# A change to a kernel

A Trainium2 kernel in raw Bass. Each change is traced through the code before it is run; then its result is given, and at the end why.

## The inputs

From the reference program:

~~~python
D_MODEL = 1024
BATCH = 1
SEQ = 512
DEPTH = 2
CHUNK = 64
HEAD_DIM = 64
MIX_WIDTH = D_MODEL
N_HEADS_TOTAL = MIX_WIDTH // HEAD_DIM
SWA_HEADS = N_HEADS_TOTAL // 2
SWA_KV_HEADS = SWA_HEADS // 4
FOX_HEADS = N_HEADS_TOTAL // 4
MLSTM_HEADS = N_HEADS_TOTAL - SWA_HEADS - FOX_HEADS
SWA_Q = SWA_HEADS * HEAD_DIM
SWA_KV = SWA_KV_HEADS * HEAD_DIM
FOX_W = FOX_HEADS * HEAD_DIM
MLSTM_W = MLSTM_HEADS * HEAD_DIM
IN_WIDTH = SWA_Q + 2 * SWA_KV + 3 * FOX_W + FOX_HEADS + 4 * MLSTM_W + 2 * MLSTM_HEADS
WINDOW = 128
WIN_CHUNKS = WINDOW // CHUNK
QBLK = 128
D_FF = 4 * D_MODEL
ROPE_THETA = 10000.0
EPS = 1e-6
SB_HEADS = 4
MLA_HEADS = 4
RWKV_HEADS = 8
SB_WIDTH = SB_HEADS * HEAD_DIM
MLA_WIDTH = MLA_HEADS * HEAD_DIM
RWKV_WIDTH = RWKV_HEADS * HEAD_DIM
MIX_WIDTH_2 = SB_WIDTH + MLA_WIDTH + RWKV_WIDTH
MLA_Q_LORA = 192
MLA_KV_LORA = 128
MLA_NOPE_DIM = 64
MLA_ROPE_DIM = 32
MLA_V_DIM = HEAD_DIM
RWKV_DECAY_LORA = 64
RWKV_AAA_LORA = 64
RWKV_GATE_LORA = 128
def setup_inputs(seed=0):
    out = dict(first_inputs(seed))
    for name, value in second_inputs(seed + 1).items():
        if name != "x":
            out[name + "_2"] = value
    return out
def setup_inputs(seed=0):
    import zlib
    import numpy as np
    out = dict(_drawn_inputs(seed))
    spreads = {}
    factors = {'norm1': 2.889,
     'swa_q_norm': 8.0,
     'swa_k_norm': 8.0,
     'swa_sinks': 8.0,
     'fox_q_norm': 8.0,
     'fox_k_norm': 8.0,
     'mlstm_i_bias': 64.0,
     'mlstm_out_norm': 6.944,
     'mla_q_norm_2': 8.0,
     'mla_kv_norm_2': 8.0,
     'rwkv_w2_2': 4.65,
     'rwkv_a0_2': 7.136,
     'rwkv_gn_g_2': 8.0,
     'rwkv_gn_b_2': 21.49,
     'ffn_conv_b_2': 8.0}
    for name, (base, spread) in spreads.items():
        noise = np.random.default_rng([zlib.crc32(name.encode()), seed]).standard_normal(out[name].shape)
        drawn = base * np.exp(spread * noise) if base else spread * noise
        out[name] = __import__('jax').numpy.asarray(drawn.astype(out[name].dtype))
    for name, factor in factors.items():
        out[name] = (out[name] * factor).astype(out[name].dtype)
    return out
~~~

## The kernel

This version passes the check below. Parts that the changes do not touch are left out, as marked.

~~~python
import numpy as np
import concourse.bass as bass
from concourse import mybir
from collections import namedtuple
from contextlib import ExitStack
NEG = -1.0e30
EPS = 1e-6
A_QK, A_G = 1664, 2572
ALPHA = 4 ** 0.25
CW = {}
def _lay(table, names):
    at = 0
# ... lines 13 to 111 left out
def first_group(l):
    return l * GROUPS_A if l < 2 else 2 * GROUPS_A + (l - 2) * GROUPS_B
def split_plan():
    slot, prev, at_start = [], [], []
# ... lines 116 to 124 left out
        first = []
        if i in (first_group(0) + 11, first_group(1) + 11):
            ring, turn = [1, 2, 0], 0
        elif i in (first_group(2) + 4, first_group(3) + 4):
            ring, turn = [0, 1], 0
        elif i in (first_group(2) + 12, first_group(3) + 12):
# ... lines 131 to 157 left out
    def chunk(key, i, ng):
        nonlocal value
        for g in range(ng):
            if g < ng - 1:
                value += 1
            else:
                for b in range(4):
                    value += 1
                    full[key, b] = value
            used[i + g] = value
        return i + ng
# ... lines 169 to 196 left out
    def __call__(self, key, by=1):
        self[key] = self.get(key, 0) + by
        return self[key]
def turns(*strands):
    strands = list(strands)
    while strands:
        for g in list(strands):
            if next(g, "end") == "end":
                strands.remove(g)
# ... lines 206 to 216 left out
def program(nc, ap):
# ... lines 218 to 220 left out
    with ctx:
        def sb(name, w, dt=f32):
# ... lines 223 to 237 left out
        LN, L2 = two("LN", 2560, "L2", 2048)
        SM = sb("SM", 1400)
        RAW = sb("RAW", 4096)
        HA, H2 = two("HA", 8192, "H2", 8192)
        SC, SPL = two("SC", 12288, "SPL", 12288)
        R, U = two("R", 12288, "Uu", 10240)
# ... lines 244 to 251 left out
        used_at, full_at = product_plan()
# ... lines 253 to 264 left out
        def last(a, n):
            return a.unsqueeze(2).to_broadcast([a.shape[0], a.shape[1], n])
        def v3(a, n):
            return a.rearrange("p (a b) -> p a b", a=n)
        def h4(a):
            return a.rearrange("p (h s) -> p h s", h=4)
        def bank(i, w=512):
            return psum[:, i * 512:i * 512 + w]
        def raw(i):
            return RAW[:, (i % 2) * 2048:(i % 2) * 2048 + stream[i][1]]
        def slot(i):
            if slot_of[i] == 3:
                return U[:, 7168:9216], L2[:, 0:2048]
            o = slot_of[i] * 4096
            return SPL[:, o:o + 2048], SPL[:, o + 2048:o + 4096]
        def Xt(t):
            return X[:, t * 1024:(t + 1) * 1024]
        def Xh(h, t):
            return X[:, t * 1024 + h * 512:t * 1024 + (h + 1) * 512]
        def h2(k):
            return H2[:, k * 1024:k * 1024 + 512], H2[:, k * 1024 + 512:k * 1024 + 1024]
        def u2(i):
            o = (i % 10) * 1024
            return U[:, o:o + 512], U[:, o + 512:o + 1024]
        norm_at = [R[:, 2048:3072], R[:, 3072:4096], R[:, 10240:11264], R[:, 11264:12288]]
        part, stats = SM[:, 1336:1344], SM[:, 1304:1352]
        tl = [R[:, 10240 + i * 512:10752 + i * 512] for i in range(4)]
        sets = ([0, 1, 2, 3], [4, 5, 6, 7])
        rms = [SM[:, 1344 + 4 * t:1348 + 4 * t] for t in range(4)]
        roots = SM[:, 1344:1360].rearrange("p (t i) -> p t i", t=4)[:, :, 1]
# ... lines 295 to 301 stand in the diff
        sm_next = 0
# ... lines 303 to 322 left out
        class Unit(namedtuple("Unit", "nh per k0 k1 score val dst sink fq fb n")):
            def blocks(self):
                return (self.k1 - self.k0) // 128
            def scores(self, i):
                b = 2 * i
                ps = psum[:, b * 512:b * 512 + 1024].rearrange("p (h k) -> p h k", h=self.nh)
                return ps[:, :, self.k0:self.k1]
# ... lines 330 to 336 stand in the diff
                rows = slice(64 * (i // 2), 64 * (i // 2) + 64)
                return QT[rows, 2 * p + i % 2, n * 128:(n + 1) * 128], QT[rows, 4, n * 128 - 128 + k0:n * 128 + 128]
            def val(i, b):
# ... lines 340 to 360 stand in the diff
                    SM[:, 1280 + 16 * i:1296 + 16 * i])
        ZT = R[:, 9216:11648].rearrange("p (t c) -> p t c", t=4)
        YB = SC[:, 8192:12288].rearrange("p (t c) -> p t c", t=4)
# ... lines 364 to 374 left out
        UB = [SC[:, 8192 + b * 1024 + 256:8192 + b * 1024 + 769] for b in range(4)]
# ... lines 376 to 378 left out
        def mla(n, m):
            K = (n + 1) * 128
            y0 = 256 + 128 * m
# ... lines 382 to 388 stand in the diff
            o, m = (i - 2) * 2048, 1336 + 16 * (i - 2)
# ... lines 390 to 435 left out
        def tensor(pe):
# ... lines 437 to 441 left out
            def mm(out, l_, r_, start=True, stop=True):
                return pe.matmul(out, l_, r_, start=start, stop=stop)
            def tr(out, i):
                return pe.transpose(out, i, C("ident"))
            def bank_free(b):
                if b in free:
                    pe.wait_ge(*free.pop(b))
            def done_mm(ins):
                ins.then_inc(s.mm, 1)
                at["mm"] += 1
                return at["mm"]
# ... lines 453 to 470 left out
            def from_h2(k):
                pe.wait_ge(s.hl, at["h2"] + k + 1)
                return h2(k)
# ... lines 474 to 532 left out
            def turned_y(src, chunks, banks):
                for c, b in zip(chunks, banks):
# ... lines 535 to 573 stand in the diff
                return (s.ea, n("ea")) if b % 2 else (s.ev, n("ev"))
            def by_add(b):
                return s.xadd, n("xadd")
            def gates(l):
                i = at["group"]
                at["group"] += 1
                hi, lo = slot(i)
                pe.wait_ge(s.lo, i + 1)
# ... lines 582 to 597 left out
            def dense(l, key, acts, kt=(4, 4), tiles=False):
                chunk((*key, 0), len(kt), acts, "T", sets[0], kt=kt, freed=by_add)
                if tiles:
                    by_tiles((*key, 1), acts, sets[1], kt, by_add)
                else:
                    chunk((*key, 1), len(kt), acts, "T", sets[1], kt=kt, freed=by_add)
            def attend(i, u):
# ... lines 605 to 614 left out
                for h in (0, 2, 1, 3) if u.sink is not None else range(u.nh):
                    l_, r_ = u.score(h)
                    ins = pe.matmul(ps[:, h, :], l_, r_, start=u.sink is None, stop=u.sink is not None,
                                    skip_group_check=True)
# ... lines 619 to 621 left out
                yield
# ... lines 623 to 629 stand in the diff
                for g in range(0, len(blocks), 4):
                    b = (b0, b1)[(g // 4) % 2]
                    if g >= 8:
                        if (g // 4) % 2 == 0:
                            pe.wait_ge(s.at_pa[i], n(("at_pa", i)))
                        else:
                            pe.wait_ge(s.at_pv[i], n(("at_pv", i)))
# ... lines 637 to 640 left out
                ng = -(-len(blocks) // 4)
                pe.wait_ge(s.at_pa[i], n(("at_pa", i)))
# ... lines 643 to 653 stand in the diff
            def strand(i, units, lag=0):
                for _ in range(lag):
                    yield
                for u in units:
                    while u.fq is not None and "fox" not in flags:
                        yield
                    while u.fq is None and u.sink is None and "mla" not in flags:
                        yield
                    yield from attend(i, u)
                flags["at", i] = True
# ... lines 664 to 786 left out
            def stick():
                for h in range(4):
# ... lines 789 to 801 left out
                    for kt in range(4):
                        W = 512 - kt * 128
# ... lines 804 to 808 left out
# ... lines 809 to 815 stand in the diff
# ... lines 816 to 1024 left out
            def post(l, t):
# ... lines 1026 to 1033 left out
                for c in range(4):
                    for g, ch in ((0, 0), (1, 1), (0, 1), (1, 0)):
                        i = 2 * t + ch
                        if i:
                            gs = slice(64 * g, 64 * g + 64)
                            Z0 = rk["XN"][(i - 1) // 2][gs, 256 * ((i - 1) % 2) + c * 64:256 * ((i - 1) % 2) + c * 64 + 64]
                            ins = mm(bank(b + g)[64 * ch:64 * ch + 64, c * 64:(c + 1) * 64],
# ... lines 1041 to 1048 stand in the diff
                    pe.wait_ge(s.po_a, 4 * l + t + 1)
# ... lines 1050 to 1052 left out
            def joint(l):
                while ("states", 3) not in flags:
                    yield
# ... lines 1056 to 1065 stand in the diff
                    i = at["group"]
                    at["group"] += 1
                    hi, lo = slot(i)
                    pe.wait_ge(s.lo, i + 1)
                    for k in range(4):
                        ah, al = of_h2(4 * g + k, False)
                        wh, wl = hi[:, k * 512:(k + 1) * 512], lo[:, k * 512:(k + 1) * 512]
# ... lines 1073 to 1098 left out
            for l in range(2):
# ... lines 1100 to 1106 left out
                if l == 0:
# ... lines 1108 to 1121 stand in the diff
                        chunk((l, "up", p, q), 2, of_h2, "F", sets[q], freed=lambda b: (s.fra, n("fra")))
# ... lines 1123 to 1127 left out
            for l in range(2):
# ... lines 1129 to 1145 left out
                turns(latent(l), stick_, strand(2, UNITS_B[2]), strand(3, UNITS_B[3]), features(l),
                      *[prep(l, t) for t in range(4)], scan(l), *[post(l, t) for t in range(4)], joint(l))
# ... lines 1148 to 1154 stand in the diff
                n_up = (4, 4, 3)
                for p in range(3):
                    for q in range(n_up[p]):
                        chunk((2 + l, "up", p, q), 2, of_h2, "F", sets[(4 * p + q) % 2],
                              freed=lambda b: (s.fba, n("fba")) if b < 2 else (s.fbv, n("fbv")))
# ... lines 1160 to 1164 left out
        def vector(v):
# ... lines 1166 to 1169 left out
            def own(ins):
                ins.then_inc(s.v_own, 1)
                v.wait_ge(s.v_own, n("own"))
            def tt(out, a, b, o):
                return v.tensor_tensor(out, a, b, o)
# ... lines 1175 to 1191 left out
            def low_part(j):
                hi, lo = slot(j)
                w = stream[j][1]
                v.wait_ge(s.hi, j + 1)
                tt(lo[:, 0:w], raw(j), hi[:, 0:w].bitcast(f32), ALU.subtract).then_inc(s.lo, 1)
                at["split"] = j + 1
            def low_parts():
                for j in splits_at[at["group"]]:
                    if j >= at["split"]:
                        low_part(j)
                at["group"] += 1
            def low_y(chunks, banks):
                for c, b in zip(chunks, banks):
# ... lines 1205 to 1221 stand in the diff
                def evict(b):
                    if b % 2 == 0:
# ... lines 1224 to 1233 stand in the diff
                low_part(first_group(2 + l) + 12)
            def joint(l):
# ... lines 1236 to 1242 stand in the diff
                    v.wait_ge(s.hh, n("hh"))
                    if gain:
                        stt(lo, bank(c), gain(c), hi.bitcast(f32), ALU.mult, ALU.subtract).then_inc(s.hl, 1)
                    else:
                        tt(lo, bank(c), hi.bitcast(f32), ALU.subtract).then_inc(s.hl, 1)
            def rms_tile(k, t, squares):
                ss, rs, tmp, sq = (rms[t][:, i:i + 1] for i in range(4))
                yield
                v.wait_ge(s.sq, squares)
                own(tt(ss, part[:, 2 * t:2 * t + 1], part[:, 2 * t + 1:2 * t + 2], ALU.add))
                ts(ss, ss, 1.0 / 1024, EPS, ALU.mult, ALU.add).then_inc(s.ss, 1)
                yield
                v.wait_ge(s.rs, 4 * k + t + 1)
                own(newton(rs, ss, tmp))
                tt(sq, rs, rs, ALU.mult).then_inc(s.nr, 1)
# ... lines 1258 to 1358 left out
            def attend(i, u):
# ... lines 1360 to 1374 left out
                elif u.fq is not None:
                    own(tt(ms, mx, u.fq, ALU.add))
                    tt(ms, u.fq, ms, ALU.subtract).then_inc(s.at_n[i], 1)
# ... lines 1378 to 1380 left out
                yield
# ... lines 1382 to 1389 stand in the diff
                    m = min(4, count - g)
                    if (g // 4) % 2:
                        v.wait_ge(s.at_t[i], k)
# ... lines 1393 to 1401 stand in the diff
                for u in units:
                    while u.fq is not None and "fox" not in flags:
                        yield
                    while u.fq is None and u.sink is None and "mla" not in flags:
                        yield
                    yield from attend(i, u)
                    yield
                flags["at", i] = True
            def head(l):
                g0, g1, g2, lfF, ig, lfM, F = (sm_at[x] for x in ("g0", "g1", "g2", "lfF", "ig", "lfM", "F"))
                v.wait_ge(s.par, 16 * (l + 1))
                tt(v3(g0, 4), Z[:, :, 2560:2572], mid(par(PA, P, "gb"), 4), ALU.add).then_inc(s.hd, 1)
# ... lines 1414 to 1428 left out
            def mlstm(l):
# ... lines 1430 to 1512 left out
                for u in range(2):
# ... lines 1514 to 1545 left out
                    tt(HC, NU[:, :, 0:64], last(den, 64), ALU.mult).then_inc(s.ml_x, 1)
# ... lines 1547 to 1551 left out
                    own(newton(rsh, ssh, tmh))
# ... lines 1553 to 1560 stand in the diff
                    if idx % 2 == 0:
                        v.wait_ge(s.qt, k)
# ... lines 1563 to 1569 stand in the diff
                yield
# ... lines 1571 to 1579 left out
                tt(ZT[:, :, 0:192], ZT[:, :, 0:192], last(rs[:, 0:4], 192), ALU.mult).then_inc(s.lt, 1)
                yield
                tt(ZT[:, :, 192:320], ZT[:, :, 192:320], last(rs[:, 4:8], 128), ALU.mult).then_inc(s.lt, 1)
            def stick():
                for h in range(4):
                    for kt in range(4):
                        o, W = off[kt], 512 - kt * 128
                        k = n("st_s")
                        if kt % 2 == 0:
# ... lines 1589 to 1601 stand in the diff
                        t_ = tm[:, off[kt]:off[kt] + W]
                        v.wait_ge(s.st_c, n("st_c"))
                        tt(t_, zs[:, off[kt]:off[kt] + W], bank(kt, W), ALU.subtract).then_inc(s.st_d, 1)
                        v.wait_ge(s.st_d, n("st_d"))
                        ins = tt(t_[:, 0:128], t_[:, 0:128], C("sbadd"), ALU.add)
                        if kt == 3:
# ... lines 1608 to 1614 stand in the diff
                flags["sb"] = True
            def latent(l):
# ... lines 1617 to 1799 left out
            for l in range(2):
# ... lines 1801 to 1819 left out
                while beside:
                    one_turn(beside)
# ... lines 1822 to 1830 stand in the diff
                v.wait_ge(s.nr, 4 * n["norms"])
                for p in range(4):
                    for q in range(2):
                        chunk(2)
                        for b in range(4):
# ... lines 1836 to 1838 left out
                            tt(T, T, T, ALU.mult).then_inc(s.fv, 1)
                            v.wait_ge(s.uh, n("uh"))
                            tt(u2(i)[1], T, u2(i)[0].bitcast(f32), ALU.subtract).then_inc(s.ul, 1)
                    left = dense((l, "down", p), norm="rms" if p == 3 and l == 0 else None, scaled=True)
            for l in range(2):
# ... lines 1844 to 1851 left out
                def shifted(c, b, ub, k):
                    v.wait_ge(s.ea, 20 + 24 * l + k)
                    stt(F_[:, c, :], bank(b), omu(l, c), ub[:, 0:512], ALU.mult, ALU.add).then_inc(s.ev, 1)
                for b in range(2):
                    shifted(12 + b, b, UM[b], 7 + b)
                stick_ = stick()
# ... lines 1858 to 1864 stand in the diff
                turns(latent(l), stick_, strand(2, UNITS_B[2]), strand(3, UNITS_B[3]), features(l),
                      *[prep(l, t) for t in range(4)], scan(l), *[post(l, t) for t in range(4)], first_split_b(l),
# ... lines 1867 to 1872 left out
                UP = [SM[:, 0:514], SM[:, 514:1028]]
# ... lines 1874 to 1892 left out
        def scalar(a):
# ... lines 1894 to 1897 left out
            def act(out, in_, f, bias=None, scale=1.0, acc=None):
                if acc is not None:
                    if bias is not None:
                        return a.activation(out, in_, f, scale=scale, bias=bias, accum_out=acc)
                    return a.activation(out, in_, f, scale=scale, accum_out=acc)
                if bias is not None:
                    return a.activation(out, in_, f, scale=scale, bias=bias)
                return a.activation(out, in_, f, scale=scale)
            def own(ins):
                ins.then_inc(s.a_own, 1)
                a.wait_ge(s.a_own, n("own"))
# ... lines 1909 to 1924 left out
            def high_parts():
                for j in splits_at[at["group"]]:
                    if j >= at["split"]:
                        high_part(j)
                at["group"] += 1
            def high_y(chunks, banks):
                for c, b in zip(chunks, banks):
                    a.wait_ge(s.ht, n("ht"))
                    act(h2(c)[0], bank(b), ACT.Copy).then_inc(s.hh, 1)
            def first_split(l):
                while ("at", 2) not in flags:
                    yield
                a.wait_ge(s.at_y[2], len(UNITS_A[2]) * (l + 1))
                high_part(first_group(l) + 11)
            def first_split_b(l):
# ... lines 1940 to 1942 left out
                high_part(first_group(2 + l) + 12)
# ... lines 1944 to 1962 stand in the diff
                def evict(b):
                    if b % 2:
                        a.wait_ge(s.mm, full_at[key, b])
                        act(dst(b), bank(banks[b], w), ACT.Copy).then_inc(s.ea, 1)
                        n("ea")
                return evict
            def transposed(gain=None):
                for c in range(8):
                    a.wait_ge(s.ht, n("ht"))
                    act(h2(c)[0], bank(c), ACT.Copy, scale=gain(c) if gain else 1.0).then_inc(s.hh, 1)
            def square(h, t):
                act(norm_at[t][:, h * 512:(h + 1) * 512], Xh(h, t), ACT.Square,
                    acc=part[:, 2 * t + h:2 * t + h + 1]).then_inc(s.sq, 1)
            def rms_tile(k, t, x=None):
                ss, rs, tmp = (rms[t][:, i:i + 1] for i in range(3))
                if x:
                    a.wait_ge(s.xadd, x)
                    square(1, t)
                    yield
                a.wait_ge(s.ss, 4 * k + t + 1)
                rsqrt0(rs, ss, tmp).then_inc(s.rs, 1)
                yield
            def ln_tile(k, t):
                mv, rs, tmp = (SM[:, 1360 + 8 * t + i:1360 + 8 * t + i + w] for i, w in ((0, 2), (3, 1), (5, 1)))
                a.wait_ge(s.ln_m, 4 * k + t + 1)
                own(act(tmp, mv[:, 1:2], ACT.Ln, bias=C("eps", 1, 2)))
                act(rs, tmp, ACT.Exp, scale=-0.5).then_inc(s.ln_r, 1)
            def dense(norm=None):
                strands = []
                k = 0
                if norm == "rms":
                    k = n("norms") - 1
                elif norm == "ln":
                    k = n("lns") - 1
                for h in range(2):
                    def add(b, h=h):
                        x = n("xadd")
                        if norm == "rms" and h == 0:
                            a.wait_ge(s.xadd, x)
                            square(h, b)
                        if norm == "ln" and h == 1:
                            ln_tile(k, b)
                        if norm == "rms" and h == 1:
                            strands.append(rms_tile(k, b, x))
                        if b < 3:
                            one_turn(strands)
                    chunk(2, add, norm == "ln" and h == 1)
                return strands
            def qk_norm(l):
                sm = SM[:, 1000:1216]
                for t in (0, 2, 1, 3):
# ... lines 2014 to 2020 left out
                    act(base[:, 0:1024], Z[:, t, 0:1024], ACT.Square).then_inc(s.n_sq, 1)
# ... lines 2022 to 2038 left out
            def attend(i, u):
# ... lines 2040 to 2049 left out
                for h in range(u.nh):
# ... lines 2051 to 2056 stand in the diff
                    m = min(4, count - g)
                    if (g // 4) % 2 == 0:
                        a.wait_ge(s.at_t[i], k)
# ... lines 2060 to 2065 stand in the diff
                for u in units:
                    while u.fq is not None and "fox" not in flags:
                        yield
                    while u.fq is None and u.sink is None and "mla" not in flags:
                        yield
                    yield from attend(i, u)
                    yield
                flags["at", i] = True
# ... lines 2074 to 2153 left out
            def stick():
                for h in range(4):
                    for kt in range(4):
                        o, W = off[kt], 512 - kt * 128
                        k = n("st_s")
                        if kt % 2:
# ... lines 2160 to 2166 stand in the diff
                    own(act(tm, tm, ACT.Exp, scale=-1.0))
# ... lines 2168 to 2236 left out
            def prep(l, t):
                XN, T1, LT = (rk[x][t] for x in ("XN", "T1", "LT"))
                b0, b1 = 2 * t, 2 * t + 1
                W, U = of_tile(KKv, t), of_tile(kF, t)
# ... lines 2241 to 2300 left out
            for l in range(2):
# ... lines 2302 to 2330 left out
                    one_turn(beside)
# ... lines 2332 to 2340 stand in the diff
                for p in range(4):
                    for q in range(2):
                        chunk(2)
                        for b in range(4):
                            i = p * 8 + q * 4 + b
                            T = tl[i % 4]
                            a.wait_ge(s.mm, full_at[(l, "up", p, q), b])
                            act(T, bank(sets[q][b]), ACT.Relu).then_inc(s.fra, 1)
                            if i >= 10:
                                a.wait_ge(s.mm, full_at[(l, "down", (i - 10) // 8, 1), 3])
                            a.wait_ge(s.fv, n("fv"))
                            act(u2(i)[0], T, ACT.Copy).then_inc(s.uh, 1)
                    left = dense("rms" if p == 3 and l == 0 else None)
            for l in range(2):
# ... lines 2355 to 2363 left out
                def mu_part(key, c, b, ub):
                    a.wait_ge(s.mm, full_at[key])
                    act(ub[:, 1:513], bank(b), ACT.Copy, scale=par(PS, PSM, f"mu_{l}", c, c + 1)).then_inc(s.ea, 1)
                    n("ea")
                for b in range(2):
                    mu_part((2 + l, "mixed", b), 12 + b, b, UM[b])
                for t in range(4):
                    a.wait_ge(s.mm, full_at[2 + l, "mixed", 2 + t])
                    act(ZT[:, t, 352:608], bank(2 + t, 256), ACT.Copy).then_inc(s.ea, 1)
                    n("ea")
                stick_ = stick()
                for c in range(3):
# ... lines 2376 to 2382 stand in the diff
                turns(latent(l), stick_, strand(2, UNITS_B[2]), strand(3, UNITS_B[3]), features(l),
# ... lines 2384 to 2389 left out
                UP = [SM[:, 0:514], SM[:, 514:1028]]
# ... lines 2391 to 2412 left out
        def gpsimd(g):
            n = Tally()
            flags = {}
            def own(ins):
                ins.then_inc(s.g_own, 1)
                g.wait_ge(s.g_own, n("own"))
            def tt(out, a, b, o):
                return g.tensor_tensor(out, a, b, o)
# ... lines 2421 to 2476 left out
            def idle(k, flag):
                for _ in range(k):
                    yield
                flags[flag] = True
# ... lines 2481 to 2487 stand in the diff
                yield
# ... lines 2489 to 2565 left out
                fence()
# ... lines 2567 to 2573 stand in the diff
            def whole(k):
# ... lines 2575 to 2725 left out
~~~

## The check

Each version is built for the chip and then run in the instruction-level simulator with its race detector on. The run must end, and the outputs must be finite and agree with the reference within bounds. A version can fail by a data race, a semaphore race, a deadlock, NaN or inf, wrong values, a read of memory that it has not written, or a refusal by the build. The simulator fills memory that was never written with NaN and refuses most reads of bytes that still belong to an earlier tile.

## Change 1, to the kernel above

~~~diff
--- before.py
+++ after.py
@@ -295,7 +295,7 @@
         def plain_x(c, t):
             return X[:, t * 1024 + c * 128:t * 1024 + (c + 1) * 128]
         Z = R[:, 0:4 * A_G].rearrange("p (t c) -> p t c", t=4)
-        YA = Z[:, :, 0:1024]
+        YA = Z[:, :, 1024:1280]
         QT = HA[:, 0:13 * 512].rearrange("p (c s) -> p c s", c=13)
         QT_ORDER = (0, 4, 1, 2, 3, 5, 7, 6, 8, 9, 11, 10, 12)
         sm_at = {}
@@ -330,7 +330,7 @@
             def probs(self, S_):
                 return S_.rearrange("p (h k) -> p h k", h=self.nh)[:, :, self.k0:self.k1]
             def out(self, i):
-                return bank(2 * i, self.nh * 64).rearrange("p (h d) -> p h d", h=self.nh)
+                return bank(2 * i, self.nh * 64).rearrange("p (c q) -> p c q", q=128)
         def swa(n, p):
             k0 = 0 if n else 128
             def score(i):
@@ -340,21 +340,31 @@
                 v0 = A_QK + 64 * (i // 2)
                 return Z[:, n - (256 - k0) // 128 + 1 + b, v0:v0 + 64]
             return Unit(4, 256, k0, 256, score, val,
-                        YA[:, n, 256 * p:256 * p + 256].rearrange("p (h d) -> p h d", d=64),
+                        [U[:, n * A_G + 512 * p:n * A_G + 512 * p + 512].rearrange("p (c q) -> p c q", c=2)
+                         [:, :, 128 * i:128 * i + 128] for i in range(2)],
                         par(PA, P, "sink", 4 * p, 4 * p + 4), None, None, n)
         def fox(n, m):
             K = (n + 1) * 128
-            v0, y0 = A_QK + 128 + 128 * m, 512 + 128 * m
+            v0 = A_QK + 128 + 128 * m
             return Unit(2, 512, 0, K,
                         lambda i: (QT[64 * i:64 * i + 64, 5 + m, n * 128:(n + 1) * 128],
                                    QT[64 * i:64 * i + 64, 7 + m, 0:K]),
                         lambda i, b: Z[:, b, v0 + 64 * i:v0 + 64 * i + 64],
-                        YA[:, n, y0:y0 + 128].rearrange("p (h d) -> p h d", d=64),
+                        [L2[:, 1024 * m + 512 * i + n * 128:1024 * m + 512 * i + n * 128 + 128].unsqueeze(1)
+                         for i in range(2)],
                         None, sm_at["F"][:, n * 4 + 2 * m:n * 4 + 2 * m + 2], FB[:, 2 * m:2 * m + 2, 0:K], n)
         ua = [swa(n, p) for n in (1, 0) for p in range(2)]
         ua += [fox(n, m) for n in (3, 2) for m in range(2)] + [swa(n, p) for n in (2, 3) for p in range(2)]
         ua += [fox(n, m) for n in (1, 0) for m in range(2)]
         UNITS_A = [ua[i::3] for i in range(3)]
+        def y2(k, t):
+            if k < 4:
+                o = t * A_G + k * 256
+                return U[:, o:o + 128], U[:, o + 128:o + 256]
+            if k < 6:
+                o = (k - 4) * 1024 + t * 128
+                return L2[:, o:o + 128], L2[:, o + 512:o + 640]
+            return tuple(x[:, t * 128:(t + 1) * 128] for x in h2(k))
         AT_S = [0, 2048, 4096]
         def buf_a(i):
             return (SC[:, AT_S[i]:AT_S[i] + 1024], SC[:, AT_S[i] + 1024:AT_S[i] + 2048],
@@ -382,7 +392,7 @@
             return Unit(2, 512, 0, K,
                         lambda i: (QMT[0:96, 2 * m + i, n * 128:(n + 1) * 128], KMT[0:96, 2 * m + i, 0:K]),
                         lambda i, b: VM[:, b, 2 * m + i, :],
-                        YB[:, n, y0:y0 + 128].rearrange("p (h d) -> p h d", d=64), None, None, None, n)
+                        [YB[:, n, y0:y0 + 128].unsqueeze(1)], None, None, None, n)
         ub = [mla(n, m) for n in (3, 2, 1, 0) for m in range(2)]
         UNITS_B = {2: ub[0::2], 3: ub[1::2]}
         def buf_b(i):
@@ -535,39 +545,65 @@
                     for t in range(4):
                         ins = tr(bank(b)[:, t * 128:(t + 1) * 128], src(c, t))
                     ins.then_inc(s.ht, 1)
-            def out_tile(b):
+            def out_tile(b, first=False, parts=None):
+                parts = parts or (lambda k: tuple(x[:, b * 128:(b + 1) * 128] for x in h2(k)))
                 i = at["group"]
                 hi, lo = slot(i)
                 if b == 0:
                     pe.wait_ge(s.lo, i + 1)
-                sl = slice(b * 128, (b + 1) * 128)
                 for k in range(4):
-                    ah, al = from_h2(k) if b == 0 else h2(k)
+                    if first:
+                        from_h2(k)
+                    ah, al = parts(k)
                     wh, wl = hi[:, k * 512:(k + 1) * 512], lo[:, k * 512:(k + 1) * 512]
-                    mm(bank(sets[0][b]), ah[:, sl], wh, k == 0, False)
-                    mm(bank(sets[0][b]), ah[:, sl], wl, False, False)
-                    ins = mm(bank(sets[0][b]), al[:, sl], wh, False, False)
+                    mm(bank(sets[0][b]), ah, wh, k == 0, False)
+                    mm(bank(sets[0][b]), ah, wl, False, False)
+                    ins = mm(bank(sets[0][b]), al, wh, False, False)
                 if b == 3:
                     assert done_mm(ins) == used_at[i]
                     at["group"] += 1
-            def out_rest(key):
+            def out_rest(key, turned, parts):
                 i = at["group"]
                 at["group"] += 1
                 hi, lo = slot(i)
                 pe.wait_ge(s.lo, i + 1)
                 for b in range(4):
-                    sl = slice(b * 128, (b + 1) * 128)
                     for k in range(4):
-                        ah, al = from_h2(4 + k) if b == 0 else h2(4 + k)
+                        if b == 0 and 4 + k in turned:
+                            from_h2(4 + k)
+                        ah, al = parts(4 + k, b)
                         wh, wl = hi[:, k * 512:(k + 1) * 512], lo[:, k * 512:(k + 1) * 512]
-                        mm(bank(sets[0][b]), ah[:, sl], wh, False, False)
-                        mm(bank(sets[0][b]), ah[:, sl], wl, False, False)
-                        ins = mm(bank(sets[0][b]), al[:, sl], wh, False, k == 3)
+                        mm(bank(sets[0][b]), ah, wh, False, False)
+                        mm(bank(sets[0][b]), ah, wl, False, False)
+                        ins = mm(bank(sets[0][b]), al, wh, False, k == 3)
                     assert done_mm(ins) == full_at[(*key, 0), b]
                 assert at["mm"] == used_at[i]
                 for b in range(4):
                     free[sets[0][b]] = by_add(b)
-                    free[sets[1][b]] = (s.hl, at["h2"] + sets[1][b] + 1)
+                    if sets[1][b] in turned:
+                        free[sets[1][b]] = (s.hl, at["h2"] + sets[1][b] + 1)
+            def out_columns(key, parts):
+                for g in range(2):
+                    i = at["group"]
+                    at["group"] += 1
+                    hi, lo = slot(i)
+                    pe.wait_ge(s.lo, i + 1)
+                    for b in range(4):
+                        if g == 0:
+                            bank_free(sets[1][b])
+                        for k in range(4):
+                            ah, al = parts(4 * g + k, b)
+                            wh, wl = hi[:, k * 512:(k + 1) * 512], lo[:, k * 512:(k + 1) * 512]
+                            mm(bank(sets[1][b]), ah, wh, g == 0 and k == 0, False)
+                            mm(bank(sets[1][b]), ah, wl, False, False)
+                            ins = mm(bank(sets[1][b]), al, wh, False, g == 1 and k == 3)
+                        if g == 1:
+                            assert done_mm(ins) == full_at[(*key, 1), b]
+                        elif b == 3:
+                            done_mm(ins)
+                    assert at["mm"] == used_at[i]
+                for b in range(4):
+                    free[sets[1][b]] = by_add(b)
             def of_h2(k, wait=True):
                 return from_h2(k) if wait else h2(k)
             def by_turns(b):
@@ -623,7 +659,8 @@
                 yield
                 yield
                 yield
-                pe.wait_ge(s.at_e[i], n(("at_e", i)))
+                yield
+                pe.wait_ge(s.at_pv[i], n(("at_pv", i)))
                 S = u.probs(bufs(i, u)[0])
                 PT = bufs(i, u)[1]
                 blocks = [S[:, h, b * 128:(b + 1) * 128] for h in range(u.nh) for b in range(u.blocks())]
@@ -643,11 +680,14 @@
                 if ng >= 2:
                     pe.wait_ge(s.at_pv[i], n(("at_pv", i)))
                 nb = u.blocks()
-                for h in range(u.nh):
+                for c in range(u.nh // 2):
                     for b in range(nb):
-                        q = h * nb + b
-                        ins = mm(bank(b0)[:, h * 64:(h + 1) * 64], PT[:, q * 128:(q + 1) * 128], u.val(h, b), b == 0,
-                                 b == nb - 1)
+                        for h in (2 * c, 2 * c + 1):
+                            q = h * nb + b
+                            half = 64 * (h % 2)
+                            ins = pe.matmul(bank(b0)[half:half + 64, c * 128:(c + 1) * 128], u.val(h, b),
+                                            PT[:, q * 128:(q + 1) * 128], start=b == 0, stop=b == nb - 1,
+                                            skip_group_check=True)
                 ins.then_inc(s.at_o[i], 1)
                 yield
                 yield
@@ -809,7 +849,6 @@
                         n("st_d")
                         if kt % 2:
                             yield
-                    yield
                     pe.wait_ge(s.st_e, n("st_e"))
                     pe.wait_ge(s.st_d, n["st_d"])
                     for qt in range(4):
@@ -1041,8 +1080,9 @@
                                      rk["T1"][t][gs, 256 * ch + c * 64:256 * ch + (c + 1) * 64], Z0)
                 ins.then_inc(s.sc_y, 1)
                 yield
-                yield
-                yield
+                if t < 2:
+                    yield
+                    yield
                 if t == 1:
                     pe.wait_ge(s.po_z, 4 * l + 1)
                 elif t:
@@ -1056,10 +1096,10 @@
                 at["h2"] = n("h2", 8) - 8
                 pe.wait_ge(s.sc_k, 6 * l + 6)
                 pe.wait_ge(s.po_z, 4 * l + 2)
-                turned_y(lambda c, t: YB[:, t, c * 128:(c + 1) * 128], range(4), sets[0])
+                turned_y(lambda c, t: YB[:, t, c * 128:(c + 1) * 128], (0, 1), (0, 1))
                 for b in range(3):
                     yield
-                    out_tile(b)
+                    out_tile(b, first=b == 0)
             def mixed(l):
                 banks = [0, 1, 2, 3, 4, 5]
                 for g in range(2):
@@ -1108,14 +1148,12 @@
                     pe.wait_ge(s.cst, 16)
                 mixer_a(l)
                 fence()
-                at["h2"] = n("h2", 8) - 8
-                turned_y(lambda c, t: YA[:, t, c * 128:(c + 1) * 128], range(4), sets[1])
-                out_tile(0)
-                turned_y(lambda c, t: YA[:, t, c * 128:(c + 1) * 128], range(4, 8), sets[1])
-                for b in range(1, 4):
-                    out_tile(b)
-                out_rest((l, "out"))
-                chunk((l, "out", 1), 2, of_h2, "T", sets[1], freed=by_add)
+                at["h2"] = n("h2", 2) - 8
+                turned_y(lambda c, t: YA[:, t, c * 128 - 768:c * 128 - 640], (6, 7), (6, 7))
+                for b in range(4):
+                    out_tile(b, parts=lambda k: y2(k, b))
+                out_rest((l, "out"), (6, 7), y2)
+                out_columns((l, "out"), y2)
                 transposed(plain_x, added)
                 for p in range(4):
                     for q in range(2):
@@ -1148,7 +1186,7 @@
                 fence()
                 turned_y(lambda c, t: YB[:, t, c * 128:(c + 1) * 128], range(4, 8), sets[1])
                 out_tile(3)
-                out_rest((2 + l, "out"))
+                out_rest((2 + l, "out"), (4, 5, 6, 7), lambda k, b: tuple(x[:, b * 128:(b + 1) * 128] for x in h2(k)))
                 by_tiles((2 + l, "out", 1), of_h2, sets[1], (4, 4), by_add)
                 n("lns")
                 transposed(plain_x, normed)
@@ -1205,17 +1243,19 @@
                     hi, lo = h2(c)
                     v.wait_ge(s.hh, n("hh"))
                     tt(lo, bank(b), hi.bitcast(f32), ALU.subtract).then_inc(s.hl, 1)
-            def chunk(ng, evict=None, tiles=False):
+            def chunk(ng, evict=None, tiles=False, late=False):
                 while at["owed"]:
                     at["owed"] -= 1
                     low_parts()
                 for g in range(ng):
                     if tiles and g == 1:
                         at["owed"] += 1
-                    else:
+                    elif not late:
                         low_parts()
                     for b in range(4):
                         one_turn(beside)
+                        if late and b == 1:
+                            low_parts()
                         if evict and g == ng - 1:
                             evict(b)
             def by_turns(key, banks, dst, w=512):
@@ -1224,10 +1264,6 @@
                         v.wait_ge(s.mm, full_at[key, b])
                         v.tensor_copy(dst(b), bank(banks[b], w)).then_inc(s.ev, 1)
                 return evict
-            def first_split(l):
-                while ("at", 2) not in flags:
-                    yield
-                low_part(first_group(l) + 11)
             def first_split_b(l):
                 while not flags.keys() >= {("post", 0), ("post", 1)}:
                     yield
@@ -1236,7 +1272,12 @@
                 while ("states", 3) not in flags:
                     yield
                 yield
-                low_y(range(4), sets[0])
+                low_y((0, 1), (0, 1))
+                for m in range(2):
+                    hi, lo = h2(2 + m)
+                    v.wait_ge(s.hh, n("hh"))
+                    tt(v3(lo, 4), YB[:, :, 256 + 128 * m:384 + 128 * m], v3(hi, 4).bitcast(f32),
+                       ALU.subtract).then_inc(s.hl, 1)
             def transposed(gain=None):
                 for c in range(8):
                     hi, lo = h2(c)
@@ -1382,8 +1423,9 @@
                 v.wait_ge(s.at_e[i], n(("at_e", i)))
                 if u.sink is not None:
                     own(tt(den, den, es, ALU.add))
-                v.reciprocal(den, den).then_inc(s.v_own, 1)
-                inverse = n("own")
+                own(v.reciprocal(den, den))
+                tt(S, S, last(den, u.k1 - u.k0), ALU.mult).then_inc(s.at_pv[i], 1)
+                yield
                 count = u.nh * u.blocks()
                 for g in range(0, count, 4):
                     k = n(("at_t", i))
@@ -1393,9 +1435,9 @@
                         v.tensor_copy(PT[:, g * 128:(g + m) * 128], bank(2 * i + 1, m * 128)).then_inc(s.at_pv[i], 1)
                 yield
                 yield
-                v.wait_ge(s.at_o[i], n(("at_o", i)))
-                v.wait_ge(s.v_own, inverse)
-                tt(u.dst, u.out(i), last(den, 64), ALU.mult).then_inc(s.at_y[i], 1)
+                if len(u.dst) == 2:
+                    v.wait_ge(s.at_e[i], n(("at_e", i)))
+                    tt(u.dst[1], u.out(i), u.dst[0].bitcast(f32), ALU.subtract).then_inc(s.at_y[i], 1)
             def strand(i, units, lag=0):
                 for _ in range(lag):
                     yield
@@ -1553,8 +1595,8 @@
                     yield
                     own(tt(HC, HC, last(rsh, 64), ALU.mult))
                     own(tt(v3(HCf, 2), v3(HCf, 2), mid(par(PA, P, "on"), 2), ALU.mult))
-                    tt(YA[:, 2 * u:2 * u + 2, 768:1024], v3(HCf, 2), Z[:, 2 * u:2 * u + 2, A_QK + 640:A_QK + 896],
-                       ALU.mult)
+                    own(tt(YA[:, 2 * u:2 * u + 2, :], v3(HCf, 2), Z[:, 2 * u:2 * u + 2, A_QK + 640:A_QK + 896],
+                           ALU.mult))
             def mixer_a(l):
                 for idx, c in enumerate(QT_ORDER):
                     k = n("qt")
@@ -1563,7 +1605,7 @@
                         sc = 0.125 if c in (0, 1, 2, 3, 5, 6, 11, 12) else 1.0
                         ts(QT[:, c, :], bank(idx % 8), sc, None, ALU.mult, None).then_inc(s.qv, 1)
                 flags.clear()
-                turns(head(l), *[strand(i, UNITS_A[i], lag=2 * i) for i in range(3)], first_split(l))
+                turns(head(l), *[strand(i, UNITS_A[i], lag=2 * i) for i in range(3)])
             def latent_norm(l):
                 ss, rs, tmp = (SM[:, 1312 + 8 * i:1320 + 8 * i] for i in range(3))
                 sq = YB[:, :, 256:576]
@@ -1589,13 +1631,13 @@
                             v.wait_ge(s.st_s, k)
                             v.tensor_copy(zs[:, o:o + W], bank(kt, W)).then_inc(s.st_z, 1)
                     yield
-                    yield
                     v.wait_ge(s.st_t, n("st_t"))
                     own(stt(lk, zs, 0.0, tm, ALU.max, ALU.add))
                     for kt in range(4):
                         d = lk[:, off[kt]:off[kt] + 128]
                         ins = tt(d, d, C("sbm"), ALU.mult)
                     ins.then_inc(s.st_l, 1)
+                    yield
                     yield
                     for kt in range(4):
                         W = 512 - kt * 128
@@ -1608,7 +1650,6 @@
                             ins.then_inc(s.st_x, 1)
                         if kt % 2:
                             yield
-                    yield
                     v.wait_ge(s.st_o, n("st_o"))
                     v.tensor_copy(YB[:, :, h * 64:(h + 1) * 64], v3(bank(3, 256), 4)).then_inc(s.st_y, 1)
                     yield
@@ -1822,9 +1863,9 @@
                 fence()
                 mixer_a(l)
                 fence()
-                low_y(range(4), sets[1])
+                low_part(first_group(l) + 11)
+                low_y((6, 7), (6, 7))
                 low_part(first_group(l) + 12)
-                low_y(range(4, 8), sets[1])
                 left = dense((l, "out"), norm="rms")
                 transposed(lambda c: par(PS, PSM, f"n2_{l}", c, c + 1))
                 turns(*left)
@@ -1858,7 +1899,7 @@
                 for c in range(3):
                     if c == 0:
                         beside += [stick_, latent_norm(l)]
-                    chunk(2, lambda b: shifted(4 * c + b, sets[1][b], UB[b], 13 + 4 * c + b))
+                    chunk(2, lambda b: shifted(4 * c + b, sets[1][b], UB[b], 13 + 4 * c + b), late=True)
                 beside.clear()
                 fence()
                 flags.clear()
@@ -1944,19 +1985,24 @@
             def joint(l):
                 while ("states", 3) not in flags:
                     yield
-                high_y(range(4), sets[0])
+                high_y((0, 1), (0, 1))
+                for m in range(2):
+                    act(v3(h2(2 + m)[0], 4), YB[:, :, 256 + 128 * m:384 + 128 * m], ACT.Copy).then_inc(s.hh, 1)
+                yield
                 high_part(first_group(2 + l) + 13)
-            def chunk(ng, evict=None, tiles=False):
+            def chunk(ng, evict=None, tiles=False, late=False):
                 while at["owed"]:
                     at["owed"] -= 1
                     high_parts()
                 for g in range(ng):
                     if tiles and g == 1:
                         at["owed"] += 1
-                    else:
+                    elif not late:
                         high_parts()
                     for b in range(4):
                         one_turn(beside)
+                        if late and b == 1:
+                            high_parts()
                         if evict and g == ng - 1:
                             evict(b)
             def by_turns(key, banks, dst, w=512):
@@ -2051,6 +2097,7 @@
                     ins = act(S[:, h, :], logits[:, h, :], ACT.Exp, bias=ms[:, h:h + 1], acc=den[:, h:h + 1])
                 ins.then_inc(s.at_e[i], 1)
                 yield
+                yield
                 count = u.nh * u.blocks()
                 for g in range(0, count, 4):
                     k = n(("at_t", i))
@@ -2060,6 +2107,8 @@
                         act(PT[:, g * 128:(g + m) * 128], bank(2 * i, m * 128), ACT.Copy).then_inc(s.at_pa[i], 1)
                 yield
                 yield
+                a.wait_ge(s.at_o[i], n(("at_o", i)))
+                act(u.dst[0], u.out(i), ACT.Copy).then_inc(s.at_e[i] if len(u.dst) == 2 else s.at_y[i], 1)
             def strand(i, units, lag=0):
                 for _ in range(lag):
                     yield
@@ -2160,7 +2209,6 @@
                             a.wait_ge(s.st_s, k)
                             act(zs[:, o:o + W], bank(kt, W), ACT.Copy).then_inc(s.st_za, 1)
                             n("st_za")
-                    yield
                     a.wait_ge(s.st_z, n("st_z", 2))
                     a.wait_ge(s.st_za, n["st_za"])
                     own(act(tm, zs, ACT.Abs))
@@ -2332,9 +2380,8 @@
                 fence()
                 mixer_a(l)
                 fence()
-                high_y(range(4), sets[1])
+                high_y((6, 7), (6, 7))
                 high_part(first_group(l) + 12)
-                high_y(range(4, 8), sets[1])
                 left = dense("rms")
                 transposed(lambda c: par(PS, PSM, f"n2_{l}", c, c + 1))
                 turns(*left)
@@ -2376,7 +2423,7 @@
                     if c == 0:
                         a.wait_ge(s.ea, n["ea"])
                         beside += [stick_, latent_norm(l)]
-                    chunk(2, lambda b: mu_part(((2 + l, "r", c), b), 4 * c + b, sets[1][b], UB[b]))
+                    chunk(2, lambda b: mu_part(((2 + l, "r", c), b), 4 * c + b, sets[1][b], UB[b]), late=True)
                 beside.clear()
                 fence()
                 flags.clear()
@@ -2481,7 +2528,7 @@
             def strand(i):
                 while "mla" not in flags:
                     yield
-                yield from idle(28, ("at", i))
+                yield from idle(32, ("at", i))
             def features(l):
                 while "sb" not in flags:
                     yield
@@ -2567,7 +2614,7 @@
             for l in range(2):
                 fence()
                 flags.clear()
-                turns(latent(l), idle(4, "sb"), strand(2), strand(3), features(l), *[prep(l, t) for t in range(4)],
+                turns(latent(l), idle(0, "sb"), strand(2), strand(3), features(l), *[prep(l, t) for t in range(4)],
                       scan(l), *[post(l, t) for t in range(4)])
                 fence()
         def sync(sp):
~~~

### Trace

1. Hunks in order.
- `YA` moves to `Z[:, :, 1024:1280]`. `Unit.out` is viewed as (c q).
- swa `dst` becomes two `U` views, and fox `dst` becomes two `L2` views. `y2` is new. mla `dst` is one view of `YB`.
- `out_tile` and `out_rest` take operands through `parts`. `out_columns` is new and uses banks 4 to 7.
- PE `attend`: the wait before the transposes is `at_pv` in place of `at_e`, and the output is formed transposed.
- PE `stick`, `post` and `joint`: yields move, and only h2 chunks 0 and 1 are turned.
- Layer A output: only chunks 6 and 7 are turned. B's `out_rest` gets its arguments.
- Vector: two-chunk `low_y`, `late` splits, no `first_split`, probabilities scaled in S, and a subtract into `dst[1]`.
- Scalar: matching copies and counts. GpSimd: idle lengths only.

2. Output matmul. `pe.matmul(bank(b0)[half:half + 64, c * 128:(c + 1) * 128], u.val(h, b), PT[...])` has K=128 keys, M=64 and N=128.
- Heads 2c and 2c+1 land on partitions 0-63 and 64-127, which are separate quadrants, so the interleaved `start=b == 0` groups do not clear each other.
- c=1 starts only after c=0 has received its last block. Clearing bits then leaves the finished c=0 data alone, as the Trainium skill's PSUM page states for `first_mm`. This is legal.

3. Feature order. Head h of swa unit p lands at 256p + 128(h//2) + 64(h%2), which equals the old 256p + 64h. `y2` for k=2p+c reads `t * A_G + k * 256`. `dst` writes n*2572 + 512p + 256c, with lo 128 further on. For fox, k=4+m reads 1024m + 128t with lo at +512, and `dst` writes the same. The layouts agree.

4. Semaphore counts per unit.
- `at_pv`: Vector adds 1 for the scaling and 1 more when a second group of four blocks exists. PE waits once before the transposes and again `if ng >= 2`. The most blocks is 8 (4 heads x 2, or 2 x 4), so ng is at most 2 and the branch `g >= 8` is never entered.
- `at_e`: for A units Scalar adds 2 and Vector waits twice. For B units both counts are 1.
- `at_y`: Vector adds it for A, after ACT's copy has been waited for. ACT adds it for B. Either way the PSUM reads are over by then.

5. Is the scaling ordered? `own(v.reciprocal(den, den))` closes the read of `den`, and `tt(S, S, ...)` increments `at_pv`, which PE awaits before transposing. The definition of `S` in Vector's `attend` is left out, so its shape is not checked.

6. h2 counts in layer A. With an earlier total T, `at["h2"] = n("h2", 2) - 8` gives T-6. `from_h2(6)` then waits for T+1 and `from_h2(7)` for T+2. `low_y((6, 7), (6, 7))` supplies exactly two increments. Banks 6 and 7 are released on those same values.

7. `out_columns` counts. g=0 issues one `done_mm`, at b=3, and g=1 issues four. The plan says `value += 1` for g below ng-1, then four for the last group. They match. Starts occur once per bank, at g=0 and k=0.

8. B `joint`. `hh` and `hl` each get 2 + 2 increments, and PE reads chunks 0 to 3 through `from_h2` at b=0. `YB[:, t, 256+128m...]` now holds features x queries, so the copy into `v3(h2(2 + m)[0], 4)` gives the token order needed. ACT's read of what ACT itself wrote there needs an earlier wait that covers that write (through `at_y`, say) or an explicit drain. Such a wait would sit in left-out lines, so this stays unjudged.

9. What memory is `U`? The body of `two` is left out, but sizes decide it. If every listed tensor were separate, LN, L2, SM, RAW, HA, H2, SC, SPL, R and U would need 2560 + 2048 + 1400 + 4096 + 16384 + 24576 + 22528 = 73592 words. That is 294368 bytes per partition, well past the SBUF limit of 224 KiB. Each pair is therefore two views of one region. `tl` starting at R column 10240, exactly where `U` ends, agrees, and so does the stride `A_G` in `dst`: `U[:, n * A_G + ...]` is the old `Z[:, n, 0:1024]`.

10. Lifetime of these bytes. Previously PE read the out-projection operand from `h2`, so R was dead once it had been turned. Now PE reads R itself through `y2`, in `out_tile` (k 0 to 3) and again in `out_columns` at g=0. Column ranges are t=0: 0-1023; t=1: 2572-3595; t=2: 5144-6167; t=3: 7716-8739. Who writes R meanwhile? `norm_at = [R[:, 2048:3072], R[:, 3072:4096], R[:, 10240:11264], R[:, 11264:12288]]` is unchanged. In `dense("rms")` Scalar runs `square(h, b)` with `act(norm_at[t][:, h * 512:(h + 1) * 512], ...)`.

11. Each tile at h=0.
- b=0 writes 2048-2559, short of 2572, so it is clear.
- b=1 writes 3072-3583, inside tile 1's 2572-3595. That hits the tail of k=1's lo half (2956-3083), all of k=2 (3084-3339) and most of k=3 (3340-3595).
- b=2 and b=3 write from 10240 up, which is clear.

12. Is the b=1 write ordered after PE's last read of tile 1? Its wait is `a.wait_ge(s.xadd, x)` with x for (h=0, b=1). Vector's add into X needs only the mm count `full_at[(l, "out", 0), 1]`. PE reaches that count inside `out_rest`, after its b=1 matmuls. PE then still has `out_rest` b=2 and b=3, a wait for the next group's `s.lo`, and `out_columns` g=0 b=0 before it reads `ah, al = parts(4 * g + k, b)` for tile 1. No wait in the printed `add` or `square` asks for that later count.

13. Could a split gate it? Scalar's `high_parts()` before the evictions may wait for a slot. The ring [1, 2, 0] puts groups 11 to 14 in slots 1, 2, 0, 1, so preparing group 14 needs only group 11 finished, and group 15 only group 12. Only group 16 would need group 13, the first of `out_columns`, and that is likely split only later. `splits_at` itself is left out. The fences stand before the output projection, not inside it.

14. The h=1 squares. The b=0 write to 2560-3071 also crosses tile 1, but it follows `full_at[(l, "out", 1), 0]`, counted at g=1, and PE has read all k below 4 by then. That one is ordered. The fault is the single h=0, b=1 write.

15. Remaining places. `low_part(first_group(l) + 11)` moves after the fence, and PE's `s.lo` wait still meets it. The `late` splits and yield shifts alter issue order, and no cycle shows in the printed lines. Who else uses Z columns 1024:1280 and `LN` during layer A is left out.

16. Weighing. The certain-looking fault is ACT's square scratch overwriting `U` tile 1 while PE still has to read it in `out_columns`, with no wait between them. It arises in the first layer. Wrong values could follow from it, but the race detector should meet the unordered write and read first. The forecast is a data race in SBUF.

Verdict before the run: it fails with a data race (chance of passing: 7 in 100).

### Result

The version failed with a data race.

~~~text
RaceCondition: Single-core race (core 0)
READ(Uu) without proper synchronization with prior op WRITE(R) which is Activation instruction #194, but this READ is only synchronized with Activation instructions through #191.
Prior Instruction I-22648 : ACT Activation wait:S[s_xadd]>=2 out=[dt.float32@R_set+3072:[[12288, 128], [1, 512]], dt.float32@SM_set+1338:[[1400, 128], [1, 1]]] in=[dt.float32@X_set+1024:[[4096, 128], [1, 512]], 0, 1, 0] func=ActivationFunctionType.Square  update:S[s_sq]++1
Current Instruction I-1810 :  PE Matmult out=[dt.float32@PS_set+2560:[[4096, 128], [1, 512]]] in=[dt.float32r@SPL_set+512:[[12288, 128], [1, 512]], dt.float32r@Uu_set+2956:[[10240, 128], [1, 128]]] start_tensor_calc=False stop_tensor_calc=False tile_size=(128, 128) tile_position=(0, 0) 
~~~

## Trying a fix

Steps 10 to 13 found it. The Activation write `R_set+3072` (width 512) is `square(0, 1)`; the PE read `Uu_set+2956` (width 128) is tile 1's lo of k=1 in `out_columns`. The repair must give that half scratch outside `y2`'s columns.

~~~diff
--- before.py
+++ after.py
@@ -2018,5 +2018,6 @@
                     act(h2(c)[0], bank(c), ACT.Copy, scale=gain(c) if gain else 1.0).then_inc(s.hh, 1)
             def square(h, t):
-                act(norm_at[t][:, h * 512:(h + 1) * 512], Xh(h, t), ACT.Square,
+                row, side = {(0, 1): (2, 1), (1, 2): (1, 0)}.get((h, t), (t, h))
+                act(norm_at[row][:, side * 512:(side + 1) * 512], Xh(h, t), ACT.Square,
                     acc=part[:, 2 * t + h:2 * t + h + 1]).then_inc(s.sq, 1)
             def rms_tile(k, t, x=None):
~~~

Only two scratch halves trade places: (h=0, t=1) goes to R 10752-11263, past `y2`, and (h=1, t=2) to 3072-3583, written after `full_at[(l, "out", 1), 2]`. In the FFN, the first follows the last use of `tl[1]`, the second comes later than the old write. No count changes. Left-out uses of R, or a second race behind the first, remain the risk. Chance of passing: 80 in 100.

The patched version passed the check.

The run confirms that trading the two halves removes the reported race and that no other failure shows in the check; the patched version was not run on a chip. It cures the fault, adds no wait and gives up no part of the change. That each Vector add into `X` waits for its own matmul count, on which the order of the square moved to 3072-3583 rests, stands in left-out lines. The try's "must give that half scratch outside `y2`'s columns" is too strong, since a wait for a later `s.mm` count would also order the pair. Left-out callers of `square` were not examined.

## Why change 1 failed

The deciding rule, from the Trainium skill's architecture page, is that engines are ordered only by semaphores. The lines of `norm_at` also stand in the earlier passing kernel. There `out_columns` did not exist and the operand came from `h2`, so `R` was dead by then. On a chip the squares could replace y before PE reads it, giving wrong sums (not run).

The trace in hindsight. The forecast was right. Steps 10 to 12 decided it: the `norm_at` scratch, the overlap with tile 1, and the wait on tile 1's add alone. Step 14 also holds: the patched version puts an h=1 square on 3072-3583, and it passed.

In step 9, "Each pair is therefore two views of one region" does not follow from the sum. The 294368 bytes exceed 229376 by 64992, but sharing SC/SPL and HA/H2 would alone save 49152 + 32768 = 81920, so the sum does not force R and U to share. That R and U share is true: the message shows it for R and Uu, and for no other pair. The match of `tl` and `A_G` was supporting evidence.

Step 13 rested on the left-out `splits_at`, and the result settles that no split gated the write. Steps 5, 8 and 15 left doubts on left-out lines; the patched version changes none of those lines and passed. The trace named no second fault.

To carry over. When a matmul operand is read in place rather than from a copy, its bytes live until the last matmul that reads them. Check each later write to the same bytes, under whatever tensor name, against that last read: either the columns are apart, or the waits, directly or through other engines, put the write after the read.
